# A change to a kernel

A Trainium2 kernel in raw Bass. Each change is traced through the code before it is run; then its result is given, and at the end why.

## The inputs

From the reference program:

~~~python
D_MODEL = 1024
BATCH = 1
SEQ = 512
DEPTH = 1
N_META = 16
BLOCK = 128
N_PAD = BLOCK - N_META
EPS = 1e-6
N_BRANCH = 4
SB_DIM = 64
SB_HEADS = D_MODEL // 128
SB_W = SB_HEADS * SB_DIM
RET_QK = 64
RET_V = 128
RET_HEADS = D_MODEL // 256
RET_QK_W = RET_HEADS * RET_QK
RET_V_W = RET_HEADS * RET_V
RW_DIM = 64
RW_HEADS = D_MODEL // 128
RW_W = RW_HEADS * RW_DIM
RW_W_LORA = 64
RW_A_LORA = 64
RW_V_LORA = 32
RW_G_LORA = 128
RW_IN = 3 * RW_W + RW_W_LORA + RW_A_LORA + RW_G_LORA
RW_LN_EPS = 64e-5
SW_DIM = 64
SW_QH = D_MODEL // 128
SW_KVH = SW_QH // 4
SW_G = SW_QH // SW_KVH
SW_Q_W = SW_QH * SW_DIM
SW_KV_W = SW_KVH * SW_DIM
WINDOW = 128
D_FF = 4 * D_MODEL
IN_SIZES = (SB_W, SB_W, SB_W,
            RET_QK_W, RET_QK_W, RET_V_W, RET_V_W,
            RW_IN,
            SW_Q_W, SW_KV_W, SW_KV_W,
            N_BRANCH * D_MODEL)
N_IN = 3 * SB_W + 2 * RET_QK_W + 2 * RET_V_W + RW_IN + SW_Q_W + 2 * SW_KV_W + N_BRANCH * D_MODEL
def setup_inputs(seed: int = 0) -> dict:
    key = jax.random.key(seed)
    keys = list(jax.random.split(key, 40))
    f32 = jnp.float32
    D = D_MODEL
    def nrm(shape, scale):
        return jax.random.normal(keys.pop(), shape, f32) * scale
    def gain(shape):
        return 1.0 + nrm(shape, 0.05)
    return {
        'x': nrm((BATCH, SEQ, D), 1.0),
        'meta': nrm((N_META, D), 1.0),
        'norm1_g': gain((DEPTH, D)),
        'w_in': nrm((DEPTH, D, N_IN), D ** -0.5),
        'rw_mu': jax.random.uniform(keys.pop(), (DEPTH, RW_IN), f32),
        'rw_w0': jax.random.uniform(keys.pop(), (DEPTH, RW_W), f32, -6.0, -1.0),
        'rw_w2': nrm((DEPTH, RW_W_LORA, RW_W), 0.5 * RW_W_LORA ** -0.5),
        'rw_a0': nrm((DEPTH, RW_W), 0.5),
        'rw_a2': nrm((DEPTH, RW_A_LORA, RW_W), 0.5 * RW_A_LORA ** -0.5),
        'rw_g2': nrm((DEPTH, RW_G_LORA, RW_W), RW_G_LORA ** -0.5),
        'rw_kk': 1.0 + nrm((DEPTH, RW_W), 0.1),
        'rw_ka': 1.0 + nrm((DEPTH, RW_W), 0.1),
        'rw_rk': nrm((DEPTH, RW_HEADS, RW_DIM), 0.1),
        'rw_ln_g': gain((DEPTH, RW_W)),
        'rw_ln_b': nrm((DEPTH, RW_W), 0.02),
        'rw_v0': nrm((DEPTH - 1, RW_W), 0.5),
        'rw_v1': nrm((DEPTH - 1, D, RW_V_LORA), D ** -0.5),
        'rw_v2': nrm((DEPTH - 1, RW_V_LORA, RW_W), 0.5 * RW_V_LORA ** -0.5),
        'sw_qn_g': gain((DEPTH, SW_DIM)),
        'sw_kn_g': gain((DEPTH, SW_DIM)),
        'sw_sink': nrm((DEPTH, SW_QH), 0.5),
        'p_sb': nrm((DEPTH, SB_W, D), SB_W ** -0.5),
        'p_ret': nrm((DEPTH, RET_V_W, D), RET_V_W ** -0.5),
        'p_rw': nrm((DEPTH, RW_W, D), RW_W ** -0.5),
        'p_sw': nrm((DEPTH, SW_Q_W, D), SW_Q_W ** -0.5),
        'w_o': nrm((DEPTH, D, D), D ** -0.5),
        'norm2_g': gain((DEPTH, D)),
        'w_up': nrm((DEPTH, D, D_FF), D ** -0.5),
        'w_down': nrm((DEPTH, D_FF, D), 0.5 * D_FF ** -0.5),
    }
def setup_inputs(seed=0):
    import zlib
    import numpy as np
    out = dict(_drawn_inputs(seed))
    spreads = {}
    factors = {'rw_w2': 8.0,
     'rw_kk': 2.827,
     'rw_ln_g': 4.39,
     'rw_ln_b': 8.0,
     'sw_qn_g': 8.0,
     'sw_kn_g': 8.0,
     'sw_sink': 8.0,
     'norm2_g': 2.855}
    for name, (base, spread) in spreads.items():
        noise = np.random.default_rng([zlib.crc32(name.encode()), seed]).standard_normal(out[name].shape)
        drawn = base * np.exp(spread * noise) if base else spread * noise
        out[name] = __import__('jax').numpy.asarray(drawn.astype(out[name].dtype))
    for name, factor in factors.items():
        out[name] = (out[name] * factor).astype(out[name].dtype)
    return out
~~~

## The kernel

This version passes the check below. Parts that the changes do not touch are left out, as marked.

~~~python
from contextlib import ExitStack
import numpy as np
import concourse.bass as bass
from concourse import mybir
ALU = mybir.AluOpType
ACT = mybir.ActivationFunctionType
AX = mybir.AxisListType
F32 = mybir.dt.float32
F32R = mybir.dt.float32r
P = 128
D = 1024
KD = D // P
T = 512
NB = T // P
N_META = 16
MB = 32
L = MB + T
# ... lines 18 to 21 left out
HD = 64
SBH = 8
# ... lines 24 to 38 left out
SB_E = 3
# ... lines 40 to 154 left out
CONST_AT, _o = {}, 0
for _k, _v in CONSTS.items():
    CONST_AT[_k] = (_o, _v.shape[1])
# ... lines 158 to 166 left out
SBUF_BASE, SBUF_END, LINE = 16512, 229248, 128
def build(nc, x, meta, weights, lora, consts, params, gain, out):
    with ExitStack() as ctx:
        cursor = [SBUF_BASE]
        def place(name, shape, dt=F32, at=None):
            size = 4 * int(np.prod(shape[1:]))
            size = (size + LINE - 1) // LINE * LINE
            if at is None:
                at = cursor
            t = nc.alloc_sbuf_tensor_at(name, shape, dt, offset=at[0])
            at[0] += size
            assert at[0] <= SBUF_END, (name, at[0])
            return t
# ... lines 180 to 196 left out
        at = [region]
# ... lines 198 to 204 left out
        at = [region]
        sb_q = place("sb_q", [P, 4, T], at=at)
        sb_k = place("sb_k", [P, 4, L], at=at)
# ... lines 208 to 213 left out
        SG = place("rw_sig_g", [P, L], at=at)
# ... lines 215 to 218 left out
        WA = place("rw_wa", [P, L], at=at)
# ... lines 220 to 222 left out
        at = [mix_at]
# ... lines 224 to 235 left out
        at = [max(at[0], prep_end)]
        stage = place("stage", [P, 2, L], at=at)
        at = [mix_at]
        post = {k: place("rwp_" + k, [P, T], at=at) for k in ("sq", "rs", "bon")}
        top = SBUF_END - 4 * (2 * T + KD * T + KD * T + 2 * 4 * T)
        at = [top + 4 * 2 * T]
        gate_t = place("gate_t", [P, KD, T], at=at)
        merged = place("merged", [P, KD, T], at=at)
# ... lines 244 to 250 stand in the diff
        sb_vm = place("sb_vm", [MB, T], at=at)
        sb_kmd = place("sb_kmd", [P, 4, P], at=at)
        sb_vmd = place("sb_vmd", [P, SBH, HD], at=at)
        sb_e0 = place("sb_e0", [P, SB_N], at=at)
        sb_s_lo = place("sb_s_lo", [P, SB_N], F32R, at=[at[0]])
        sb_s = place("sb_s", [P, SB_N], at=at)
        sb_cs_lo = place("sb_cs_lo", [P, SBW[1] + SBW[2]], F32R, at=[at[0]])
        sb_cs = place("sb_cs", [P, SBW[1] + SBW[2]], at=at)
        sb_cs_hi = place("sb_cs_hi", [P, SBW[1] + SBW[2]], F32R, at=at)
# ... lines 260 to 265 stand in the diff
        assert at[0] >= sb_end_at, (at[0], sb_end_at)
        ret_in_at = at[0]
        sb_e1_at = [ret_in_at]
        sb_e = [sb_e0] + [place(f"sb_e{i}", [P, SB_N], at=sb_e1_at) for i in range(1, SB_E)]
        assert sb_e1_at[0] <= top
# ... lines 271 to 273 left out
        assert at[0] <= top
        at = [region]
        rg = place("ret_g", [P, 4, T], at=at)
        ro_at = at[0]
        ro = place("ret_o", [P, RETH, T], at=at)
        rth = place("ret_th", [P, 4, T], at=[ro_at])
# ... lines 280 to 286 left out
        at = [region]
# ... lines 288 to 294 left out
        at = [max(at[0], ret_end)]
        dq = place("sw_q", [P, 4, T], at=at)
        dk = place("sw_k", [P, L], at=at)
        dv = place("sw_v", [P, NB, P], at=at)
        assert at[0] <= ret_in_at
        dk2 = place("sw_k2", [P, 2, L], at=[ret_in_at])
        table_at = SBUF_BASE + 4 * CONST_AT["rw_mask"][0]
        assert [k for k in CONSTS][3:6] == ["rw_mask", "levels", "scan_keep"] and \
            CONST_AT["suffix"][0] - CONST_AT["rw_mask"][0] >= 2 * L
        dsq = place("sw_sq", [P, 2, L], at=[table_at])
        assert at[0] <= top
        at = [region]
# ... lines 307 to 313 left out
        pst = ctx.enter_context(nc.psum_tensor("pst", [P, 8, 512], F32))
        def scratch(name, shape):
            return nc.dram_tensor("wait_" + name, shape, F32).ap()
        spill = {"rgate": scratch("gate", (P, KD, T)), "bq": scratch("ret_q", (P, 2, T)),
                 "bk": scratch("ret_k", (P, 2, L)), "bv": scratch("ret_v", (P, NB, T)),
                 "bvm": scratch("ret_vm", (MB, T)), "bg": scratch("ret_g", (P, 4, T)),
                 "dq": scratch("sw_q", (P, 4, T)), "dk": scratch("sw_k", (P, L)),
                 "dv": scratch("sw_v", (P, NB, P)), "dvm": scratch("sw_vm", (MB, P))}
# ... lines 322 to 327 stand in the diff
        hi_ready = sem("hi_ready")
        lo_ready = sem("lo_ready")
# ... lines 330 to 335 left out
        hhi_ready = sem("hhi_ready")
        hlo_ready = sem("hlo_ready")
# ... lines 338 to 344 stand in the diff
        lg_ready, e_ready, rw_elem = sem("lg_ready"), sem("e_ready"), sem("rw_elem")
        tok_done, tok_act, tok_dve = sem("tok_done"), sem("tok_act"), sem("tok_dve")
# ... lines 347 to 365 left out
        ret_g_in, ret_v_in = sem("ret_g_in"), sem("ret_v_in")
        out_done = sem("out_done")
# ... lines 368 to 374 stand in the diff
            sem("z_done"), sem("z_ln"), sem("z_sp"), sem("z_spm"), sem("z_arg"),
# ... lines 376 to 388 stand in the diff
        ysw_ready = sem("ysw_ready")
# ... lines 390 to 394 left out
        def C(name, lo=0, hi=None, rows=P):
            a, n = CONST_AT[name]
# ... lines 397 to 407 left out
        def halves(row):
            return row.rearrange("p (a b) -> p a b", a=2)
# ... lines 410 to 412 left out
        def h_parts(b):
            if b == NB:
                return [(pst[:, 1, 0:KD * MB].rearrange("p (k c) -> p k c", k=KD), (slice(0, KD), slice(0, MB)), 3)]
            cols, n = slice(MB + P * b, MB + P * b + P), [1, 4, 6, 8][b]
            return [(pst[:, h_bank(b, i), :].rearrange("p (k c) -> p k c", k=4), (slice(4 * i, 4 * i + 4), cols), n + i)
# ... lines 418 to 422 left out
        def emptied(n):
# ... lines 424 to 428 left out
            if kind == "down":
                half, (c, kk) = a, b
# ... lines 431 to 437 stand in the diff
            return [(slice(CH * i, CH * i + CH), MB + P * (b - 1) + CH * i, CH) for i in range(2)]
# ... lines 439 to 445 left out
        def all_out(kind, job):
            return emptied(JOB_NO[job])
# ... lines 448 to 582 left out
        def _(pool):
# ... lines 584 to 597 left out
            def sb_values():
                pool.wait_ge(pool_step, 1)
                pool.wait_ge(*emptied(JOB_NO[("av", 1, 0)]))
                for h in range(SBH):
                    q = MB * (h % 4)
                    pool.dma_start(sb_vmd[q:q + MB, h, :], sb_vm[:, HD * h:HD * h + HD]).then_inc(sb_vmd_ready, 16)
# ... lines 604 to 606 left out
            def sb_mask(h):
                pool.wait_ge(z_sp, 2 * h + 1)
                keep_later(sb_s[:, 0:P].unsqueeze(1), 1).then_inc(z_spm, 1)
                pool.wait_ge(z_sp, 2 * h + 2)
                keep_later(sb_s[:, T:T + P].unsqueeze(1), 1)
                keep_later(diag23(sb_s), 2).then_inc(z_spm, 1)
            def sb_amask(h):
                e = sb_e[h % SB_E]
                pool.wait_ge(z_a, 2 * h + 2)
# ... lines 616 to 671 left out
        def _(act):
            steps = [0]
            def link(ins):
                ins.then_inc(act_step, 1)
                steps[0] += 1
                act.wait_ge(act_step, steps[0])
# ... lines 678 to 692 left out
            def token_scale(b):
# ... lines 694 to 697 left out
                A(rs0[0:r, b:b + 1], rs0[0:r, b:b + 1], ACT.Exp, scale=-0.5).then_inc(rs_ready, 1)
# ... lines 699 to 716 left out
            act.wait_ge(par_ready, 4)
            def c_copy(i):
# ... lines 719 to 722 left out
                A(halves(cbuf[:, i % 3, 1:L + 1]), pair(job_slot(n)), ACT.Copy).then_inc(c_copied, 1)
                after_job(n)
            def rw_prep(t):
# ... lines 726 to 739 left out
                A(tt["E1"][:], tt["LG"][:], ACT.Exp).then_inc(e_ready, 1)
                A(tt["E2"][:], tt["LGX"][:], ACT.Exp).then_inc(e_ready, 1)
                A(tt["E3"][:], tt["LG"][:], ACT.Exp, scale=-1.0).then_inc(e_ready, 1)
# ... lines 743 to 746 left out
                A(tt["RN"][:], tt["RN"][:], ACT.Exp, scale=-0.5, bias=float(10 * np.log(2.0))).then_inc(rn_ready, 1)
# ... lines 748 to 759 left out
            def spill_job(n):
# ... lines 761 to 765 left out
                func, scale, rows, to = ACT.Copy, 1.0, P, spill[kind]
# ... lines 767 to 770 left out
                else:
                    n_ = T
                    if kind == "rgate":
                        func, scale, dst = ACT.Tanh, 0.5, to[:, b, :]
                    elif kind in ("bv", "dv"):
                        n_ = 2 * P if kind == "bv" else P
                        cols = slice(n_ * a, n_ * a + n_)
                        if b:
                            dst = to[:, b - 1, cols]
                        else:
                            rows, dst = MB, spill[kind + "m"][:, cols]
                    else:
                        dst = to[:, a, :]
                    src, buf_in = one[0:rows, 0:n_], buf[0:rows, 0:n_]
                A(buf_in, src, func, scale=scale).then_inc(spill_copied, 1)
# ... lines 786 to 788 left out
            def reload_early():
                act.wait_ge(yl_ready, 4)
# ... lines 791 to 796 stand in the diff
                act.dma_start(rq[:], spill["bq"]).then_inc(ret_qk_in, 16)
                act.dma_start(rvm[:], spill["bvm"]).then_inc(ret_qk_in, 16)
                act.dma_start(rg[:], spill["bg"]).then_inc(ret_g_in, 16)
                act.dma_start(rv[:], spill["bv"]).then_inc(ret_v_in, 16)
                for tile, name in ((dq, "dq"), (dk, "dk"), (dv, "dv")):
                    act.dma_start(tile[:], spill[name]).then_inc(sw_in, 16)
            def job(n):
# ... lines 804 to 806 left out
                if kind in ("aq", "ak", "gate", "up") + SPILLED:
# ... lines 808 to 811 left out
                if kind == "aq":
                    A(sb_q[:, a, :], one, ACT.Copy, scale=float(HD) ** -0.5).then_inc(job_out[kind], 1)
                elif kind == "ak":
                    A(halves(sb_k[:, a, :]), two, ACT.Copy).then_inc(job_out[kind], 1)
                elif kind == "gate":
# ... lines 817 to 819 left out
                    if b % 4 == 3:
                        use_tables("exp_and_others")
                        act.wait_ge(job_out[kind], i + 1)
                        A(gate_t[:, b - 3:b + 1], gate_t[:, b - 3:b + 1], ACT.Tanh, scale=0.5).then_inc(gate_tanh, 1)
# ... lines 824 to 835 left out
            def sb_meta(grp):
                act.wait_ge(zm_done, grp + 1)
                link(A(sb_em[:], pst[:, 7, :], ACT.Abs))
# ... lines 839 to 851 stand in the diff
                e0, e1 = sb_pieces(sb_e[h % SB_E])
                act.wait_ge(z_done, 2 * h + 1)
# ... lines 854 to 863 stand in the diff
                act.wait_ge(z_spm, 2 * h + 2)
                A(sb_s_hi[1][:], sb_s[:, T:SB_N], ACT.Copy).then_inc(s_hi, 1)
                act.wait_ge(cs_ready, h + 1)
                A(sb_cs_hi[:], sb_cs[:], ACT.Copy).then_inc(cs_split, 1)
            def sb_arg(h):
                e0, e1 = sb_pieces(sb_e[h % SB_E])
# ... lines 870 to 876 stand in the diff
            def sb_end(grp):
                for t in (2 * grp, 2 * grp + 1):
                    act.wait_ge(o_done, t + 1)
                    if t == 0:
                        assert PIECES[piece[0]][0] >= y_free(BRANCH_SB)
                        act.wait_ge(dense_done, y_free(BRANCH_SB))
                    A(y_hi[:, t, :], pst[:, 1 + 2 * (t % 2), :], ACT.Copy).then_inc(yh_ready, 1)
# ... lines 884 to 890 stand in the diff
                    act.wait_ge(ro_done, b)
                    A(ro[:, :, P * (b - 1):P * b], pst[:, 7 if b % 2 else 1, :].rearrange("p (h i) -> p h i", h=RETH),
# ... lines 893 to 898 left out
            def ret_norm(h):
                act.wait_ge(rss_done, h + 1)
                link(A(rsq[:, h % 2, :], pst[:, 4 + h % 2, :], ACT.Ln, scale=-1.0 / P, bias=EPS))
                A(rsq[:, h % 2, :], rsq[:, h % 2, :], ACT.Exp, scale=-0.5).then_inc(rrs_ready, 1)
                act.wait_ge(ry_ready, h + 1)
                if h == 0:
                    assert PIECES[piece[0]][0] >= y_free(BRANCH_RET)
                    act.wait_ge(dense_done, y_free(BRANCH_RET))
                A(y_hi[:, h, :], ro[:, h, :], ACT.Copy).then_inc(yh_ready, 1)
            def sw_square(i):
# ... lines 909 to 911 left out
                if i >= 2:
                    act.wait_ge(dn_ready, i - 1)
                A(dsq[:, i % 2, 0:n], src, ACT.Square).then_inc(dsq_ready, 1)
            def sw_norm(i):
                sq = dsq[:, i % 2, 0:T if i else L]
                act.wait_ge(dss_done, i + 1)
# ... lines 918 to 922 left out
                A(sq, sq, ACT.Exp, scale=-0.5).then_inc(drs_ready, 1)
            def sw_keys():
                act.wait_ge(dn_ready, 1)
                act.wait_ge(ro_done, NB)
                for kv in range(2):
                    own, other = slice(HD * kv, HD * kv + HD), slice(HD - HD * kv, P - HD * kv)
                    act.dma_start(dk2[other, kv, :], dk[own, :]).then_inc(dk2_in, 16)
# ... lines 930 to 933 left out
            def sw_probs(i):
                st = dst_[:, i % 2]
                act.wait_ge(dmx_ready, i + 1)
                A(st[:, 2, :], st[:, 2, :], ACT.Exp).then_inc(dexp_ready, 1)
# ... lines 938 to 944 left out
            def sw_out(i):
                b, kv = i // 2, i % 2
                act.wait_ge(do_done, i + 1)
                o = pst[:, 6, P:3 * P].rearrange("p (t q) -> p t q", t=2)
                if i < YSW_STEPS:
                    A(ysw[:, 2 * kv:2 * kv + 2, P * b:P * b + P], o, ACT.Copy).then_inc(ysw_ready, 1)
# ... lines 951 to 954 left out
                A(y_hi[:, 2 * kv:2 * kv + 2, P * b:P * b + P], o, ACT.Copy).then_inc(yh_ready, 1)
# ... lines 956 to 963 left out
            def merge_tile(k):
# ... lines 965 to 967 left out
                A(x_hi[:, k, :], merged[:, k, :], ACT.Copy, scale=0.5).then_inc(m_hi, 1)
            def norm2(b):
                if b == 0:
                    act.wait_ge(m_lo, KD)
                act.wait_ge(*all_out("wo", ("wo", 3, b)))
                link(A(h2n[:, b, :], x2[:, b, :], ACT.Square, accum_out=ss2[:, 0, b:b + 1]))
                link(A(ss2[:, 1, b:b + 1], ss2[:, 0, b:b + 1], ACT.Ln, scale=1.0 / D, bias=EPS))
                A(ss2[:, 1, b:b + 1], ss2[:, 1, b:b + 1], ACT.Exp, scale=-0.5).then_inc(rs2_ready, 1)
            def norm2_turn(b):
                for k in range(KD):
                    if k % 4 == 0:
                        act.wait_ge(h2t_done, 2 * b + k // 4 + 1)
                    A(x_hi[:, k, P * b:P * b + P], norm2_psum(b, k), ACT.Copy, scale=PAR("norm2_g", k))\
                        .then_inc(h2hi_ready, 1)
# ... lines 982 to 990 stand in the diff
            nc.scalar.preload_act_table_set("exp_and_others")
            pieces(RW_PREP_FILL[1])
            for b, (n, c0) in enumerate(rw_blocks):
# ... lines 994 to 1000 left out
                for l in range(levels_of[b]):
                    for g in range(2 if l else 0):
                        act.wait_ge(c1_done[g], level0[b] - b + l)
                        for to, at_, hs, bank in by_parity(b, g):
                            last = A(C1[to, hs, 0:m], two(pst[at_, bank, 0:128])[:, :, 0:m], ACT.Copy)
# ... lines 1006 to 1032 left out
            for t in range(4):
                act.wait_ge(postv_done, t + 1)
                link(A(post["rs"][:], pst[:, 7 - 4 * (t % 2), :], ACT.Ln, scale=1.0 / HD, bias=RW_LN_EPS))
                A(post["rs"][:], post["rs"][:], ACT.Exp, scale=-0.5).then_inc(postr_ready, 1)
# ... lines 1037 to 1047 left out
        def _(dve):
            steps = [0]
            def link(ins):
                ins.then_inc(dve_step, 1)
                steps[0] += 1
                dve.wait_ge(dve_step, steps[0])
# ... lines 1054 to 1077 left out
            V.tensor_scalar(half_wa[:], par[:, a:a + 8], 0.5, None, ALU.mult).then_inc(par_ready, 1)
            a, _ = PARAM_AT["rw_ka"]
            V.tensor_scalar(one_minus_ka[:], par[:, a:a + 4], -1.0, 1.0, ALU.mult, ALU.add).then_inc(par_ready, 1)
            V.tensor_scalar(gain_q[:], PAR("qn", 0), float(HD) ** -0.5, None, ALU.mult).then_inc(par_ready, 1)
            V.memset(cbuf[:, :, 0:1], 0.0).then_inc(par_ready, 1)
            def c_mix(i, dst):
                dve.wait_ge(c_copied, i + 1)
                cur = cbuf[:, i % 3, 1:L + 1]
                link(V.tensor_tensor(cdif[:], cbuf[:, i % 3, 0:L], cur, ALU.subtract))
                V.scalar_tensor_tensor(out=dst, in0=cdif[:], scalar=PAR("rw_mu", PHASE_C[i][1]), in1=cur,
                                       op0=ALU.mult, op1=ALU.add).then_inc(c_mixed, 1)
# ... lines 1089 to 1096 stand in the diff
                c_mix(2 + 3 * t, kt)
                V.tensor_scalar(KKR, kt, PAR("rw_kk", t), None, ALU.mult).then_inc(kkr_ready, 1)
# ... lines 1099 to 1103 left out
                link(V.tensor_scalar(LAM, LAM, 1.0, -0.5 * float(np.exp(-0.5)), ALU.add, ALU.mult))
                link(V.tensor_tensor_scan(LG, C("scan_keep"), LAM, 0.0, ALU.mult, ALU.add))
                V.tensor_tensor(LGX, LG, LAM, ALU.subtract).then_inc(lg_ready, 1)
                dve.wait_ge(lora_act, 2 * t + 2)
                link(V.tensor_scalar(AA, AA, 1.0, 0.5, ALU.add, ALU.mult))
                link(V.tensor_scalar(T1, AA, PAR("rw_ka", t), one_minus_ka[:, t:t + 1], ALU.mult, ALU.add))
                link(V.tensor_tensor(kt, kt, T1, ALU.mult))
# ... lines 1111 to 1113 left out
                V.tensor_scalar(halves(RN), pst[:, 4:6, 0:HL], 1e-24, None, ALU.max).then_inc(kkclamped, 1)
# ... lines 1115 to 1134 left out
            def job(n):
# ... lines 1136 to 1147 left out
                elif kind == "proj":
# ... lines 1149 to 1152 left out
                    if a == br_order[0]:
                        V.scalar_tensor_tensor(out=merged[:, b, :], in0=gate_t[:, b, :], scalar=1.0, in1=one,
                                               op0=ALU.add, op1=ALU.mult).then_inc(job_out[kind], 1)
                    else:
                        link(V.scalar_tensor_tensor(out=one, in0=gate_t[:, b, :], scalar=1.0, in1=one,
                                                    op0=ALU.add, op1=ALU.mult))
                        V.tensor_tensor(merged[:, b, :], one, merged[:, b, :], ALU.add).then_inc(job_out[kind], 1)
                elif kind == "wo":
                    dve.wait_ge(x2_in, 16)
                    dst = x2[:, b, 2 * P * a:2 * P * a + 2 * P]
                    V.tensor_tensor(dst, pst[:, 2 * s, 0:2 * P], dst, ALU.add).then_inc(job_out[kind], 1)
                elif kind == "up":
# ... lines 1165 to 1167 left out
                    link(V.tensor_tensor(q, r, r, ALU.mult))
                    dve.wait_ge(u_hi_ready, i + 1)
                    V.tensor_tensor(u_lo[:, b, :], q, u_hi[:, b, :].bitcast(F32), ALU.subtract).then_inc(u_lo_ready, 1)
                elif kind == "down":
                    c, kk = b
                    if kk == FH // 2 - 1:
                        dve.wait_ge(dense_done, n + 1)
                        for blk in range(NB):
                            dst = x2[:, blk, T * c:T * c + T]
                            V.tensor_tensor(dst, pst[:, down_bank(c, blk), :], dst, ALU.add)\
                                .then_inc(job_out["down"], 1)
            def sb_keys():
                dve.wait_ge(zeros_ready, 3)
                dve.wait_ge(*all_out("ak", ("ak", 3, 0)))
# ... lines 1182 to 1188 stand in the diff
                                       op1=ALU.add).then_inc(zm_sp, 1)
            def sb_soft(h):
                e = sb_e[h % SB_E]
                dve.wait_ge(z_ln, 2 * h + 1)
# ... lines 1193 to 1205 stand in the diff
                link(V.tensor_tensor(cs2[:, P:], s2[:, P:], s3, ALU.add))
                V.tensor_tensor(cs1[:, P:], s1[:, P:], cs2, ALU.add).then_inc(cs_ready, 1)
                dve.wait_ge(cs_ready, h + 1)
                dve.wait_ge(s_hi, 2 * h + 3)
                V.tensor_tensor(sb_s_lo[:, T:SB_N], sb_s[:, T:SB_N], sb_s_hi[1][:].bitcast(F32), ALU.subtract)\
# ... lines 1211 to 1218 left out
            def ret_gate():
                dve.wait_ge(ret_qk_in, 48)
                for t in range(2):
                    V.tensor_tensor(rqd[:, t, :].rearrange("p (b i) -> p b i", b=NB),
# ... lines 1223 to 1229 stand in the diff
                dve.wait_ge(rkt_done, b + 1)
                V.tensor_tensor(rkd[0:n], pst[0:n, 4, 0:2 * P].rearrange("p (h d) -> p h d", h=RETH),
# ... lines 1232 to 1239 left out
            def ret_out(b):
                if b < NB:
# ... lines 1242 to 1246 left out
                    for h in range(RETH):
                        r = slice(HD * (h % 2), HD * (h % 2) + HD)
                        V.scalar_tensor_tensor(out=rsz[r, h, :], in0=rsz[r, h, :], scalar=RET_CHUNK_DECAY[h],
                                               in1=pst[r, 4, 2 * P + P * (h // 2):3 * P + P * (h // 2)],
                                               op0=ALU.mult, op1=ALU.add).then_inc(rstate, 1)
                    dve.wait_ge(rstate, 4 * b + 4)
            def ret_norm(h):
                y = ro[:, h, :]
                dve.wait_ge(rrs_ready, h + 1)
                link(V.tensor_tensor(y, y, rsq[:, h % 2, :], ALU.mult))
                V.scalar_tensor_tensor(out=y, in0=y, scalar=0.5, in1=rg[:, h, :], op0=ALU.mult, op1=ALU.mult)\
# ... lines 1258 to 1260 left out
            def sw_norm(i):
                dve.wait_ge(drs_ready, i + 1)
                y = dq[:, i - 1, :] if i else dk[:]
                V.scalar_tensor_tensor(out=y, in0=y, scalar=gain_q[:] if i else PAR("kn", 0),
                                       in1=dsq[:, i % 2, 0:T if i else L], op0=ALU.mult, op1=ALU.mult)\
                    .then_inc(dn_ready, 1)
            def sw_keys():
                dve.wait_ge(dn_ready, 1)
# ... lines 1269 to 1275 stand in the diff
                st, sc = dst_[:, i % 2], dsc[:, i % 2]
                if i >= 2:
                    dve.wait_ge(dpt_done, i - 1)
                dve.wait_ge(ds_done, i + 1)
                for j in range(4):
                    slope = 2.0 ** (-8.0 * (4 * kv + j + 1) / SWH)
                    V.scalar_tensor_tensor(out=sc[:, j, MB:w], in0=C("sw_bias", MB if b else MB + P, MB + 2 * P),
                                           scalar=slope, in1=pst[:, 4 + j % 2, 2 * P * (j // 2):2 * P * (j // 2) + w - MB],
                                           op0=ALU.mult, op1=ALU.add)
                for par_ in range(2):
                    last = V.tensor_tensor(sc[:, par_:4:2, 0:MB],
                                           pst[:, 6 + par_, 0:2 * MB].rearrange("p (h m) -> p h m", h=2),
                                           C("sw_bias", 0, MB).unsqueeze(1).broadcast_to([P, 2, MB]), ALU.add)
                last.then_inc(ds_read, 1)
                dve.wait_ge(ds_read, i + 1)
                sink = par[:, PARAM_AT["sink"][0] + 4 * kv:PARAM_AT["sink"][0] + 4 * kv + 4]
                link(V.tensor_reduce(st[:, 0, :], sc[:, :, 0:w], AX.X, ALU.max))
                link(V.tensor_tensor(st[:, 0, :], st[:, 0, :], sink, ALU.max))
                link(V.tensor_scalar(st[:, 0, :], st[:, 0, :], -1.0, None, ALU.mult))
                V.tensor_tensor(st[:, 2, :], st[:, 0, :], sink, ALU.add).then_inc(dmx_ready, 1)
# ... lines 1296 to 1310 left out
            def sw_out(i):
                b, kv = i // 2, i % 2
# ... lines 1313 to 1338 left out
            for b, (n, c0) in enumerate(rw_blocks):
# ... lines 1340 to 1383 left out
                for g in range(2):
                    ts = slice(2 * g, 2 * g + 2)
                    for ci, (_, col, _) in enumerate(chunks_of(b)):
                        c = 2 * b - 1 + ci if b else 0
                        bank = 4 + 2 * g + ci
# ... lines 1389 to 1402 left out
                for ci in range(2):
# ... lines 1404 to 1411 left out
                    V.tensor_tensor(nxt, nxt, NG[:, ci], ALU.add).then_inc(q_ready, 1)
                    dve.wait_ge(q_ready, c + 1)
            def post_center(t):
                dve.wait_ge(post_done, 3 * t + 1)
                V.scalar_tensor_tensor(out=KR[:, t, 0, MB:L], in0=pst[:, 4 - 3 * (t % 2), :], scalar=-1.0 / HD,
                                       in1=KR[:, t, 0, MB:L], op0=ALU.mult, op1=ALU.add).then_inc(postc_ready, 1)
# ... lines 1418 to 1441 left out
        def _(pe):
# ... lines 1443 to 1500 left out
            feature_job(PHASE_C[0], ALL, 1, 2)
# ... lines 1502 to 1508 stand in the diff
                    pe.wait_ge(lora_act, 2 * t)
                for i in range(2):
                    last = M(pst[:, 4 + i, 0:HL], w2[:, P * t:P * t + P], WA[0:HD, HL * i:HL * i + HL],
                             start=True, stop=True)
                last.then_inc(lora_done, 1)
                for i in range(2):
                    last = M(pst[:, 6 + i, 0:HL], a2[:, P * t:P * t + P], WA[HD:P, HL * i:HL * i + HL],
# ... lines 1516 to 1538 left out
            def job(n, part, parts):
# ... lines 1540 to 1590 left out
                elif kind == "down":
# ... lines 1592 to 1597 left out
                    for j in range(2):
                        f = 2 * kk + j
                        ws = slice(T * j, T * j + T)
                        for blk in range(NB):
# ... lines 1602 to 1604 left out
                            toks = slice(P * blk, P * blk + P)
# ... lines 1606 to 1608 left out
                    last.then_inc(dense_done, 1)
            def sb_rows(h):
# ... lines 1611 to 1631 stand in the diff
                grp, j = h // 4, h % 4
                o = 2 * P + 3 * MB - MB * j
                suffix, ones, meta_rows = sb_mask_r[:, 0:P], sb_mask_r[:, P:2 * P], sb_mask_r[:, o:o + P]
                def add(kb, first, mask, values):
                    bank, c = SB_AT[kb]
                    return M(pst[:, bank, c + first:c + SBW[kb]], mask, values, start=False, stop=True,
                             skip_group_check=True)
                def add_meta(first, values):
                    return M(pst[:, 7, first:T], meta_rows, values, start=False, stop=True, skip_group_check=True)
                def add_own(part, half):
                    def s(kb):
                        c = SB_COL[kb] - (0 if part else T * half)
                        return (sb_s_lo if part else sb_s_hi[half])[:, c:c + SBW[kb]]
                    if half == 0:
                        add(0, 0, suffix, s(0))
# ... lines 1647 to 1666 left out
                add(0, P, ones, sb_cs_lo[:, 0:SBW[1]]).then_inc(z_arg, 1)
                add(1, P, ones, sb_cs_lo[:, SBW[1]:]).then_inc(z_arg, 1)
# ... lines 1669 to 1672 left out
            def sb_o(h):
# ... lines 1674 to 1679 left out
                if h == 1:
                    pe.wait_ge(*all_out("av", ("av", 1, NB)))
                bank = 1 + 2 * (t % 2)
# ... lines 1683 to 1688 left out
            def sb_end(grp):
                pe.wait_ge(sb_vmd_ready, 16 * SBH)
# ... lines 1691 to 1714 left out
            def ret_out(b):
# ... lines 1716 to 1725 left out
                if b:
                    pe.wait_ge(rsc_ready, 2 * b)
                    if b == 1:
                        pe.wait_ge(rqd_ready, 2)
# ... lines 1730 to 1739 left out
            def sw_sum(i):
                pe.wait_ge(dsq_ready, i + 1)
                if i:
                    pe.wait_ge(drs_ready, i)
# ... lines 1744 to 1748 left out
                last.then_inc(dss_done, 1)
            def sw_scores(i):
                b, kv = i // 2, i % 2
# ... lines 1752 to 1758 stand in the diff
                w = 2 * P if b else P
                for j in range(4):
                    h = 4 * kv + j
                    r = slice(HD * (h % 2), HD * (h % 2) + HD)
                    o = 2 * P * (j // 2)
                    M(pst[:, 4 + j % 2, o:o + w], dq[r, h // 2, P * b:P * b + P],
                      dk2[r, kv, MB + P * (b + 1) - w:MB + P * (b + 1)], start=True, stop=True)
                if i >= 2:
                    pe.wait_ge(ysw_ready, i - 1)
                for j in range(4):
                    h = 4 * kv + j
                    r = slice(HD * (h % 2), HD * (h % 2) + HD)
                    last = M(pst[:, 6 + j % 2, MB * (j // 2):MB * (j // 2) + MB], dq[r, h // 2, P * b:P * b + P],
                             dk2[r, kv, 0:MB], start=True, stop=True)
                last.then_inc(ds_done, 1)
            def sw_turn(i):
                b = i // 2
                pe.wait_ge(dp_ready, i + 1)
                own = MB + (P if b else 0)
# ... lines 1778 to 1788 left out
            def sw_out(i):
                b, kv = i // 2, i % 2
# ... lines 1791 to 1806 left out
                for t in range(2):
                    for par_ in range(2):
                        last = M(o[par_][:, t], dvmd[:, kv, 2 * t + par_, :], dpmt[:, i % 2, :], start=False, stop=True,
                                 skip_group_check=True)
# ... lines 1811 to 1832 left out
            for b, (n, c0) in enumerate(rw_blocks):
# ... lines 1834 to 1924 left out
                for ci, (_, col, _) in enumerate(chunks):
# ... lines 1926 to 1934 left out
                    if ci == 0:
                        for t in range(4):
                            for own in range(2):
                                for cj, (rows, _, _) in enumerate(chunks):
                                    for par_ in range(2):
                                        h = 2 * t + par_
                                        dst = pst[HD * par_:HD * par_ + HD, 6 + cj, CH * t:CH * t + CH]
                                        if own:
                                            last = M(dst, FK[rows, h, 1, :], AM[rows, h, 3, :], start=False, stop=True,
                                                     skip_group_check=True)
                                        else:
                                            M(dst, VT[rows, HD * h:HD * h + HD], AM[rows, h, 1, :], start=(t == 0),
                                              stop=True, skip_group_check=True)
                        last.then_inc(yi_done, 1)
                        pe.wait_ge(yi_done, b)
                    for t in range(4):
                        for par_ in range(2):
                            r = slice(HD * par_, HD * par_ + HD)
                            last = M(pst[r, 6 + ci, CH * t:CH * t + CH], QQ[r, c % 2, t, :], KR[r, t, 1, col:col + CH],
# ... lines 1954 to 1960 stand in the diff
            for t in range(4):
# ... lines 1962 to 1964 left out
                M(pst[:, 6, :], g2[:, P * t:P * t + P], SG[:, MB:L], start=True, stop=True).then_inc(post_done, 1)
# ... lines 1966 to 2002 left out
~~~

## The check

Each version is built for the chip and then run in the instruction-level simulator with its race detector on. The run must end, and the outputs must be finite and agree with the reference within bounds. A version can fail by a data race, a semaphore race, a deadlock, NaN or inf, wrong values, a read of memory that it has not written, or a refusal by the build. The simulator fills memory that was never written with NaN and refuses most reads of bytes that still belong to an earlier tile.

## Change 1, to the kernel above

~~~diff
--- before.py
+++ after.py
@@ -244,7 +244,7 @@
         y_hi = place("y_hi", [P, 4, T], F32R, at=at)
         y_lo = place("y_lo", [P, 4, T], F32R, at=at)
         SBW = [T, T - P, T - 2 * P, T - 3 * P]
-        SB_COL = [0, T, 2 * T - P, 3 * T - 3 * P]
+        SB_COL = [0, T, 2 * T, 2 * T - P]
         SB_N = sum(SBW)
         at = [sb_at]
         sb_v = place("sb_v", [P, NB, T], at=at)
@@ -260,6 +260,10 @@
         sb_em = place("sb_em", [P, T], at=at)
         sb_sm = place("sb_sm", [P, T], at=at)
         sb_end_at = at[0]
+        at = [SBUF_BASE + 4 * CONST_AT["rw_mask"][0]]
+        sb_qx = place("sb_qx", [P, 2, T - P], at=at)
+        sb_kx = [place("sb_kx0", [P, 2 * P], at=at), place("sb_kx1", [P, 2 * P], at=[top + 4 * (SB_N - T)])]
+        assert at[0] <= SBUF_BASE + 4 * CONST_AT["suffix"][0] and SB_N - T + 2 * P <= 2 * T
         sb_s_hi = [place("sb_s_hi0", [P, T], F32R, at=lor_at), place("sb_s_hi1", [P, SB_N - T], F32R, at=[top])]
         assert lor_at[0] <= lor_end and SB_N - T <= 2 * T
         at = [top - 4 * (2 * T + 2 * L + T)]
@@ -322,6 +326,7 @@
         def sem(name):
             return ctx.enter_context(nc.semaphore(name))
         const_in, table_in = sem("const_in"), sem("table_in")
+        swap_in = [sem(f"swap_in{i}") for i in range(2)]
         xb_in = [sem(f"xb_in{b}") for b in range(NB)]
         x_in = sem("x_in")
         raw_in = [sem(f"raw_in{i}") for i in range(RAW_SLOTS)]
@@ -338,7 +343,7 @@
         par_ready = sem("par_ready")
         zeros_ready = sem("zeros_ready")
         c_copied, c_mixed = sem("c_copied"), sem("c_mixed")
-        mix_tanh, sg_ready = sem("mix_tanh"), sem("sg_ready")
+        tanh_done = sem("tanh_done")
         lora_done, lora_act = sem("lora_done"), sem("lora_act")
         kkr_ready, kksq_ready, kksum_done, kkclamped, rn_ready = (
             sem("kkr_ready"), sem("kksq_ready"), sem("kksum_done"), sem("kkclamped"), sem("rn_ready"))
@@ -368,7 +373,7 @@
         job_out = {k: sem(k + "_out") for k in
                    ("aq", "ak", "av", "gate", "proj", "wo", "up", "down")}
         gate_tanh = sem("gate_tanh")
-        sb_kmd_ready, sb_vmd_ready = sem("sb_kmd_ready"), sem("sb_vmd_ready")
+        keys_copied, sb_vmd_ready = sem("keys_copied"), sem("sb_vmd_ready")
         zm_done, zm_ln, zm_sp, zm_arg, zm_a = (
             sem("zm_done"), sem("zm_ln"), sem("zm_sp"), sem("zm_arg"), sem("zm_a"))
         z_done, z_ln, z_sp, z_spm, z_arg, z_a, z_am, o_done = (
@@ -376,13 +381,13 @@
             sem("z_a"), sem("z_am"), sem("o_done"))
         sb_used = sem("sb_used")
         s_hi, s_lo, cs_ready, cs_split = sem("s_hi"), sem("s_lo"), sem("cs_ready"), sem("cs_split")
-        rg_tanh, rqd_ready = sem("rg_tanh"), sem("rqd_ready")
+        rqd_ready = sem("rqd_ready")
         rkt_done, rkd_ready, rs_done, rsc_ready, rkv_done, rstate, ro_done, ro_ready = (
             sem("rkt_done"), sem("rkd_ready"), sem("rs_done"), sem("rsc_ready"), sem("rkv_done"), sem("rstate"),
             sem("ro_done"), sem("ro_ready"))
         rsq_ready, rss_done, rrs_ready, ry_ready = sem("rsq_ready"), sem("rss_done"), sem("rrs_ready"), sem("ry_ready")
-        dsq_ready, dss_done, drs_ready, dn_ready, dk2_own, dk2_in = (
-            sem("dsq_ready"), sem("dss_done"), sem("drs_ready"), sem("dn_ready"), sem("dk2_own"), sem("dk2_in"))
+        dsq_ready, dss_done, drs_ready, dn_ready, dk2_in = (
+            sem("dsq_ready"), sem("dss_done"), sem("drs_ready"), sem("dn_ready"), sem("dk2_in"))
         ds_done, ds_read, dmx_ready, dexp_ready, dp_ready, dpt_done, dpt_act, dpt_dve, do_done = (
             sem("ds_done"), sem("ds_read"), sem("dmx_ready"), sem("dexp_ready"), sem("dp_ready"), sem("dpt_done"),
             sem("dpt_act"), sem("dpt_dve"), sem("do_done"))
@@ -431,7 +436,8 @@
                 return job_out["down"], 4 * (2 * half + c) + 4
             return job_out[kind], kind_no(n) + 1
         def diag23(tile):
-            return tile[:, SB_COL[2] - P:SB_N].rearrange("p (a b) -> p a b", a=2)[:, :, P:2 * P]
+            return tile[:, SB_COL[3]:SB_COL[3] + 2 * P].rearrange("p (a b) -> p a b", a=2)
+        sb_rest = pst[:, 5:7, :].rearrange("p a b -> p (a b)")[:, 0:SB_N - T]
         def chunks_of(b):
             if b == 0:
                 return [(slice(0, MB), 0, MB)]
@@ -791,6 +797,9 @@
                 for i in range(2):
                     act.wait_ge(spill_out[i], 16 * (len(SPILL_NO) // 2))
                 act.dma_start(gate_t[:], spill["rgate"]).then_inc(gates_in, 16)
+                act.wait_ge(*all_out("aq", ("aq", 3, 0)))
+                swap_halves(0)
+                swap_halves(1)
             def reload_late():
                 act.wait_ge(yl_ready, 8)
                 act.dma_start(rk[:], spill["bk"]).then_inc(ret_qk_in, 16)
@@ -839,13 +848,18 @@
                 link(A(sb_em[:], sb_em[:], ACT.Exp, scale=-1.0))
                 A(sb_em[:], sb_em[:], ACT.Ln, bias=1.0).then_inc(zm_ln, 1)
             def sb_pieces(tile):
-                return tile[:, 0:T], tile[:, T:SB_N].rearrange("p (a b) -> p a b", a=2)
+                return tile[:, 0:T], tile[:, T:SB_N]
             def sb_prep():
                 high(UNIT_NO[units_of(("av", 1, 0))[-1]] + 1)
                 act.wait_ge(yl_ready, 4)
                 A(sb_mask_r[:, 0:P], C("suffix"), ACT.Copy)
                 A(sb_mask_r[:, P:2 * P], C("neg_ones"), ACT.Copy)
                 A(sb_mask_r[:, 2 * P:], C("carry_meta"), ACT.Copy).then_inc(s_hi, 1)
+            def swap_halves(t):
+                for to, at_ in ((slice(0, HD), slice(HD, P)), (slice(HD, P), slice(0, HD))):
+                    act.dma_start(sb_kx[t % 2][to, :].rearrange("p (a b) -> p a b", a=2),
+                                  sb_k[at_, t, MB:].rearrange("p (a b) -> p a b", a=2)[:, :, P:2 * P]).then_inc(swap_in[t % 2], 16)
+                    act.dma_start(sb_qx[to, t % 2, :], sb_q[at_, t, P:T]).then_inc(swap_in[t % 2], 16)
             def sb_z(h):
                 if h >= SB_E:
                     act.wait_ge(sb_used, (h - SB_E) // 2 + 1)
@@ -854,10 +868,12 @@
                 link(A(e0, pst[:, 4, :], ACT.Abs))
                 A(e0, e0, ACT.Exp, scale=-1.0)
                 act.wait_ge(z_done, 2 * h + 2)
-                link(A(e1, pst[:, 5:7, 0:3 * P], ACT.Abs))
+                link(A(e1, sb_rest, ACT.Abs))
                 A(e0, e0, ACT.Ln, bias=1.0).then_inc(z_ln, 1)
                 link(A(e1, e1, ACT.Exp, scale=-1.0))
                 A(e1, e1, ACT.Ln, bias=1.0).then_inc(z_ln, 1)
+                if h in (1, 3):
+                    swap_halves((h + 3) // 2)
             def sb_sums(h):
                 act.wait_ge(z_spm, 2 * h + 1)
                 A(sb_s_hi[0][:], sb_s[:, 0:T], ACT.Copy).then_inc(s_hi, 1)
@@ -870,7 +886,7 @@
                 act.wait_ge(z_arg, 2 * h + 1)
                 A(e0, pst[:, 4, :], ACT.Exp).then_inc(z_a, 1)
                 act.wait_ge(z_arg, 2 * h + 2)
-                A(e1, pst[:, 5:7, 0:3 * P], ACT.Exp).then_inc(z_a, 1)
+                A(e1, sb_rest, ACT.Exp).then_inc(z_a, 1)
                 if h % 4 == 3:
                     act.wait_ge(zm_arg, h // 4 + 1)
                     A(sb_em[:], pst[:, 7, :], ACT.Exp).then_inc(zm_a, 1)
@@ -884,7 +900,7 @@
             def ret_gate():
                 use_tables("exp_and_others")
                 act.wait_ge(ret_g_in, 16)
-                A(rth[:], rg[:], ACT.Tanh, scale=0.5).then_inc(rg_tanh, 1)
+                A(rth[:], rg[:], ACT.Tanh, scale=0.5).then_inc(tanh_done, 1)
                 use_tables("natural_log_exp_and_others")
             def ret_out(b):
                 if b:
@@ -982,9 +998,9 @@
             c_copy(0)
             c_copy(1)
             act.wait_ge(c_mixed, 1)
-            A(WA[0:HD, :], WA[0:HD, :], ACT.Tanh).then_inc(mix_tanh, 1)
+            A(WA[0:HD, :], WA[0:HD, :], ACT.Tanh).then_inc(tanh_done, 1)
             act.wait_ge(c_mixed, 2)
-            A(SG[:], SG[:], ACT.Tanh, scale=0.5).then_inc(mix_tanh, 1)
+            A(SG[:], SG[:], ACT.Tanh, scale=0.5).then_inc(tanh_done, 1)
             act.wait_ge(par_ready, 3)
             for t in range(4):
                 rw_prep(t)
@@ -1089,8 +1105,8 @@
                 dve.wait_ge(c_mixed, i + 1)
             c_mix(0, WA[:])
             c_mix(1, SG[:])
-            dve.wait_ge(mix_tanh, 2)
-            V.tensor_scalar(SG[:], SG[:], 1.0, 0.5, ALU.add, ALU.mult).then_inc(sg_ready, 1)
+            dve.wait_ge(tanh_done, 2)
+            V.tensor_scalar(SG[:], SG[:], 1.0, 0.5, ALU.add, ALU.mult).then_inc(par_ready, 1)
             for t in range(4):
                 LAM, AA, LG, LGX, KKR, T1, SQ, RN, BB, E1, E2, E3 = (tt[k][:] for k in tmp_names)
                 kt, rt = KH[:, t, :], KR[:, t, 1, :]
@@ -1182,7 +1198,7 @@
                 for h in range(SBH):
                     r = slice(HD * (h % 2), HD * (h % 2) + HD)
                     V.tensor_copy(sb_kmd[r, h // 2, MB * (h % 4):MB * (h % 4) + MB], sb_k[r, h // 2, 0:MB])\
-                        .then_inc(sb_kmd_ready, 1)
+                        .then_inc(keys_copied, 1)
             def sb_meta(grp):
                 dve.wait_ge(zm_ln, grp + 1)
                 V.scalar_tensor_tensor(out=sb_sm[:], in0=pst[:, 7, :], scalar=0.0, in1=sb_em[:], op0=ALU.max,
@@ -1193,13 +1209,13 @@
                 V.scalar_tensor_tensor(out=sb_s[:, 0:T], in0=pst[:, 4, :], scalar=0.0, in1=e[:, 0:T],
                                        op0=ALU.max, op1=ALU.add).then_inc(z_sp, 1)
                 dve.wait_ge(z_ln, 2 * h + 2)
-                V.scalar_tensor_tensor(out=halves(sb_s[:, T:SB_N]), in0=pst[:, 5:7, 0:3 * P], scalar=0.0,
-                                       in1=halves(e[:, T:SB_N]), op0=ALU.max, op1=ALU.add).then_inc(z_sp, 1)
+                V.scalar_tensor_tensor(out=sb_s[:, T:SB_N], in0=sb_rest, scalar=0.0, in1=e[:, T:SB_N],
+                                       op0=ALU.max, op1=ALU.add).then_inc(z_sp, 1)
             def sb_sums(h):
                 dve.wait_ge(s_hi, 2 * h + 2)
                 V.tensor_tensor(sb_s_lo[:, 0:T], sb_s[:, 0:T], sb_s_hi[0][:].bitcast(F32), ALU.subtract).then_inc(s_lo, 1)
                 dve.wait_ge(z_spm, 2 * h + 2)
-                s1, s2, s3 = sb_s[:, SB_COL[1]:SB_COL[2]], sb_s[:, SB_COL[2]:SB_COL[3]], sb_s[:, SB_COL[3]:SB_N]
+                s1, s2, s3 = (sb_s[:, SB_COL[kb]:SB_COL[kb] + SBW[kb]] for kb in (1, 2, 3))
                 cs1, cs2 = sb_cs[:, 0:SBW[1]], sb_cs[:, SBW[1]:SBW[1] + SBW[2]]
                 V.tensor_copy(cs2[:, 0:P], s2[:, 0:P])
                 V.tensor_copy(cs1[:, 0:P], s1[:, 0:P])
@@ -1223,7 +1239,7 @@
                                     rq[:, t, :].rearrange("p (b i) -> p b i", b=NB),
                                     C("ret_qdec", P * t, P * t + P).unsqueeze(1).broadcast_to([P, NB, P]),
                                     ALU.mult).then_inc(rqd_ready, 1)
-                dve.wait_ge(rg_tanh, 1)
+                dve.wait_ge(tanh_done, 3)
                 V.scalar_tensor_tensor(out=rg[:], in0=rth[:], scalar=1.0, in1=rg[:], op0=ALU.add, op1=ALU.mult)
             def ret_scores(b):
                 n = P if b else MB
@@ -1269,7 +1285,7 @@
                 dve.wait_ge(ro_done, NB)
                 for kv in range(2):
                     own = slice(HD * kv, HD * kv + HD)
-                    V.tensor_copy(dk2[own, kv, :], dk[own, :]).then_inc(dk2_own, 1)
+                    V.tensor_copy(dk2[own, kv, :], dk[own, :]).then_inc(keys_copied, 1)
             def sw_scores(i):
                 b, kv = i // 2, i % 2
                 w = MB + (2 * P if b else P)
@@ -1502,7 +1518,7 @@
             feature_job(PHASE_C[1], ALL, 1, 2)
             def lora(t):
                 if t == 0:
-                    pe.wait_ge(mix_tanh, 1)
+                    pe.wait_ge(tanh_done, 1)
                     pe.wait_ge(table_in, 32)
                 else:
                     pe.wait_ge(kkclamped, t)
@@ -1611,21 +1627,29 @@
                 return slice(HD * (h % 2), HD * (h % 2) + HD)
             def sb_meta(grp):
                 if grp == 0:
-                    pe.wait_ge(sb_kmd_ready, SBH)
+                    pe.wait_ge(keys_copied, SBH)
                 else:
                     pe.wait_ge(zm_a, grp)
                 for t in (2 * grp, 2 * grp + 1):
                     last = M(pst[:, 7, :], sb_kmd[:, t, :], sb_q[:, t, :], start=(t == 2 * grp), stop=(t == 2 * grp + 1))
                 last.then_inc(zm_done, 1)
-            SB_AT = [(4, 0), (5, 0), (6, 0), (6, 2 * P)]
+            SB_AT = [(4, 0), (5, 0), (6, 0), (5, 3 * P)]
             def sb_z(h):
                 r = sb_rows(h)
+                t, other = h // 2, sb_rows(h + 1)
+                if h:
+                    pe.wait_ge(swap_in[t % 2], 16 * 4 * (t // 2 + 1))
                 for kb in range(NB):
                     if h and kb < 2:
                         pe.wait_ge(z_a, 2 * h - 1 + kb)
                     bank, c = SB_AT[kb]
-                    last = M(pst[:, bank, c:c + T - P * kb], sb_k[r, h // 2, MB + P * kb:MB + P * kb + P],
-                             sb_q[r, h // 2, P * kb:T], start=(kb < 3), stop=True, skip_group_check=(kb == 3))
+                    if h and kb in (1, 3):
+                        keys = sb_kx[t % 2][other, P * (kb // 2):P * (kb // 2) + P]
+                        queries = sb_qx[other, t % 2, P * (kb - 1):T - P]
+                    else:
+                        keys, queries = sb_k[r, t, MB + P * kb:MB + P * kb + P], sb_q[r, t, P * kb:T]
+                    last = M(pst[:, bank, c:c + T - P * kb], keys, queries,
+                             start=(kb < 3), stop=True, skip_group_check=(kb == 3))
                     if kb in (0, NB - 1):
                         last.then_inc(z_done, 1)
             def sb_arg(h):
@@ -1752,7 +1776,7 @@
                 if i == 0:
                     pe.wait_ge(rrs_ready, RETH)
                     pe.wait_ge(dn_ready, 5)
-                    pe.wait_ge(dk2_own, 2)
+                    pe.wait_ge(keys_copied, SBH + 2)
                     pe.wait_ge(dk2_in, 32)
                 else:
                     pe.wait_ge(ds_read, i)
@@ -1954,7 +1978,7 @@
                                      start=False, stop=True, skip_group_check=True)
                     last.then_inc(yy_done, 1)
             pe.wait_ge(yy_copied, 2 * NB)
-            pe.wait_ge(sg_ready, 1)
+            pe.wait_ge(par_ready, 5)
             def post_sum(t):
                 M(pst[:, 4 - 3 * (t % 2), :], headsum, KR[:, t, 0, MB:L], start=True, stop=True).then_inc(post_done, 1)
             post_sum(0)
~~~

### Trace

1. Hunks in order.
- `SB_COL` becomes [0, 512, 1024, 896]; `SBW` = [512, 384, 256, 128], `SB_N` = 1280.
- New `sb_qx` [P,2,384] and `sb_kx0` [P,256] at the `rw_mask` constants; `sb_kx1` at `top + 4*768`.
- New semaphores `swap_in[0..1]`.
- `mix_tanh` and `rg_tanh` merge into `tanh_done`; `sg_ready` goes into `par_ready`; `sb_kmd_ready` and `dk2_own` merge into `keys_copied`.
- `diag23` re-indexed; `sb_rest` is a flat view of banks 5 and 6.
- `reload_early` issues `swap_halves(0)` and `swap_halves(1)`.
- `sb_pieces` flat; `swap_halves` defined (four DMAs); ACT `sb_z` and `sb_arg` use `sb_rest`; swaps 2 and 3 follow heads 1 and 3.
- DVE: renamed increments, flat `sb_soft`, `s1, s2, s3` by `SBW`.
- PE: renamed waits, `SB_AT[3]` = (5, 384), `sb_z` takes blocks 1 and 3 from the swapped copies for h ≥ 1.

2. Layout. Bank 5 holds block 1 in columns 0:384 and block 3 in 384:512; bank 6 holds block 2 in 0:256. Flat, `sb_rest` has block 1 at 0, block 3 at 384, block 2 at 512, 768 columns. Adding T gives 512, 896, 1024, equal to `SB_COL[1]`, `[3]`, `[2]`. `diag23` covers 896:1152: block 3 and the first 128 columns of block 2, both diagonals. `pst` rows hold 8×512 contiguous floats, so the flat run stays inside its partition; bank 6 columns 256:512 are not read.

3. Accumulation bits. Block 3 has `start=False` in bank 5. Block 1 has `start=True` there earlier in the same head, with 128 output partitions. The Trainium skill, "PSUM — Partial Sum Buffer", states that a first matmul clears the bits of the whole bank on the quadrants written. Columns 384:512 are then clear and block 3 overwrites. Block 2's start touches bank 6 only.

4. Swap indices. `sb_k[at_, t, MB:]` has 512 columns; a=2 and `[:, :, P:2P]` select 128:256 and 384:512, key blocks 1 and 3. `P*(kb//2)` gives 0 and 128. `sb_qx` holds queries 128:512; kb=1 reads 0:384, kb=3 reads 256:384, which are queries 384:512. `other = sb_rows(h+1)` is the opposite half, where the swap put head h; for h=7 it is rows 0:64. Both operands start on one partition. Values are unchanged.

5. Space. `sb_qx` 3072 bytes plus `sb_kx0` 1024 is 1024 floats; the assert compares this with `suffix` − `rw_mask`, of which the passing code shows only ≥ 1088, which suffices. `sb_kx1` spans top+3072 to top+4096, after `sb_s_hi1` (3072 bytes) and before `gate_t` at top+4096.

6. `swap_in` counts. Each swap adds 64. Heads 1: `swap_in[0]` ≥ 64; 2, 3: `swap_in[1]` ≥ 64; 4, 5: `swap_in[0]` ≥ 128; 6, 7: `swap_in[1]` ≥ 128. Can swap 2 fill the count of swap 0? It is issued after ACT `wait_ge(z_done, 4)`, raised by head 1's last matmul, which follows PE's wait for 64. Matmuls complete in program order (the Trainium skill, "TensorE: Matmul & The Clock Gate"), so slot 0 is also no longer read. Swap 3 follows `z_done` ≥ 8 likewise. No cycle: head 4 waits for a swap issued after head 1.

7. Sources of the swaps. Swaps read `sb_q` and `sb_k`, written by ACT jobs. The only new wait is `all_out("aq", ("aq", 3, 0))`, that is `job_out["aq"]` ≥ 4. It covers `sb_q`. `sb_k[:, 0]` and `sb_k[:, 1]` increment `job_out["ak"]`, and a DMA issued from ACT does not wait for earlier ACT copies to complete. The order rests on the `ak` jobs 0 and 1 preceding `aq` 3 on ACT, or on the `spill_out` waits covering later ACT copies. The job order is left out. Swaps 2 and 3 follow `z_done`, which follows PE's `keys_copied` ≥ 8, after `all_out("ak", ("ak", 3, 0))`. The placement of `reload_early` relative to `aq` 3 is also left out; a wait before that job would hang.

8. Overwritten constants. The swaps write over `rw_mask`, `levels` and perhaps `scan_keep`. `act.wait_ge(yl_ready, 4)` opens `reload_early`, after the RW branch's output, which depends on those readers. `dsq` later writes the same bytes; it follows `sw_in`, issued after `yl_ready` ≥ 8, after the SB output and all `sb_z` reads. `sb_kx1` lies in the 2T area above `top`, whose earlier user is left out; `sb_s_hi1` shares that area.

9. Row tiles in one bank. Blocks 0 and 2 use rows r, blocks 1 and 3 rows `other`. Banks 4 and 6 take r; bank 5 takes only `other` within `sb_z`. For h=0 all use r. Across heads, bank 5 is rewritten after `z_a` ≥ 2h, past ACT's read. No two row tiles share a bank at once.

10. `tanh_done`. All three increments come from ACT in program order; thresholds 1, 2, 3 name one increment each.

11. `keys_copied`. Eight DVE increments in `sb_keys`, two in `sw_keys`. PE waits for 8, then 10. `sw_keys` follows `dn_ready`, which needs the reload after `yl_ready` ≥ 8, so SB comes first. One engine increments, so the counts are unambiguous.

12. `par_ready`. Four printed DVE increments, and ACT's `wait_ge(par_ready, 4)` before `c_copy` agrees with a total of 4. The fifth follows `tanh_done` ≥ 2, which follows `c_mixed`, `c_copied` and so the wait for 4. ACT's later wait for 3 is already covered by its wait for 4. PE's 5 means the `SG` update, provided no further increment lies in the omitted lines.

13. Semaphore count: two added, and `mix_tanh`, `sg_ready`, `rg_tanh`, `dk2_own` net three removed, so the total falls by one.

14. DVE neighbours. `sb_sums` reads `s1..s3` after `z_spm` ≥ 2h+2; `s3` is 896:1024 with width 128, matching `cs2[:, P:]`. `add_own` uses `SB_COL[kb] − T` and `SB_AT`, consistent with step 2. The SBUF-to-SBUF DMAs are plain fp32 copies, legal from ACT, and their later dims stay inside the row.

15. Weighing. No printed line shows a fault. The riskiest new access is swap 0 and 1 reading `sb_k` with a wait on `aq` only; it is closed by `act.wait_ge(*all_out("aq", ("aq", 3, 0)))` if the key jobs precede that job, which is not printed. A data race there is the alternative. The forecast is a pass.

Verdict before the run: it passes the check (chance of passing: 62 in 100).

### Result

The version passed the check. It also gave the right result on a Trainium2 chip.

## Why change 1 passed

A near version failed with a data race:

~~~text
PsumBankConflict: PSUM bank conflict (core 0): PE WRITE(pst) and the earlier PE WRITE(pst) both use PSUM bank 5, partitions 0-31, and nothing orders them: the earlier instruction is PE instruction #3861 and engine PE is only synchronized with PE instructions through #3857. PSUM collision: two Tensor Engine matmuls from different row tiles (stationary operands at SBUF partitions 0 and 64, tiling mode 64x128) write the same PSUM bank quadrant (partitions 0-127 and 0-127) without ordering. The PE array runs different row tiles of one tiling mode concurrently; on trn2 this is NRT error 1004 (PSUM_COLLISION) at 4 or more fp32 columns per matmul and silently wrong sums at 1-2 columns.
[cut]
~~~

From that version to this one:

~~~diff
--- before.py
+++ after.py
@@ -858,5 +858,6 @@
             def swap_halves(t):
                 for to, at_ in ((slice(0, HD), slice(HD, P)), (slice(HD, P), slice(0, HD))):
-                    act.dma_start(sb_kx[t % 2][to, :], sb_k[at_, t, MB + P:MB + 3 * P]).then_inc(swap_in[t % 2], 16)
+                    act.dma_start(sb_kx[t % 2][to, :].rearrange("p (a b) -> p a b", a=2),
+                                  sb_k[at_, t, MB:].rearrange("p (a b) -> p a b", a=2)[:, :, P:2 * P]).then_inc(swap_in[t % 2], 16)
                     act.dma_start(sb_qx[to, t % 2, :], sb_q[at_, t, P:T]).then_inc(swap_in[t % 2], 16)
             def sb_z(h):
@@ -1643,6 +1644,6 @@
                         pe.wait_ge(z_a, 2 * h - 1 + kb)
                     bank, c = SB_AT[kb]
-                    if h and kb in (1, 2):
-                        keys = sb_kx[t % 2][other, P * (kb - 1):P * kb]
+                    if h and kb in (1, 3):
+                        keys = sb_kx[t % 2][other, P * (kb // 2):P * (kb // 2) + P]
                         queries = sb_qx[other, t % 2, P * (kb - 1):T - P]
                     else:
~~~

The most fragile place is PE `sb_z`, which for h ≥ 1 mixes two row tiles within one head: blocks 0 and 2 read rows `r`, the swapped blocks read rows `other`. The Trainium skill, "PSUM — Partial Sum Buffer", states that different row tiles cannot write one bank at the same time and that software must order them. `SB_AT = [(4, 0), (5, 0), (6, 0), (5, 3 * P)]` puts blocks 1 and 3 in bank 5, and `if h and kb in (1, 3):` sends both through `other`. Within `sb_z` each bank then sees one row tile per head. Between heads, `pe.wait_ge(z_a, 2 * h - 1 + kb)` at kb = 1 waits for 2h, the previous head's ScalarE read of `sb_rest`.

The near version had `if h and kb in (1, 2):`. With block 3 at (5, 384), block 1 wrote bank 5 from `other` and block 3 from `r`, and no wait stands before kb = 3. Its message reports two PE writes to bank 5 from stationary operands at partitions 0 and 64, unordered. These match blocks 1 and 3 of one head, and the diff above, which puts both blocks on `other`, is the whole difference from the passing version. The skill and the message both give error 1004 for this on trn2; no chip run of that version is shown. Before the change all four blocks used `r`.

The trace in hindsight. Step 9 decided it: "bank 5 takes only `other` within `sb_z`" is the property that the near version lacked. The last step ranked the `sb_k` reads of swaps 0 and 1 as riskiest, not this bank.

Steps 7, 8, 11 and 12 rested partly on left-out lines: the job order, the place of `reload_early`, the earlier users of the reused bytes, further `par_ready` increments. The pass settles them for this build: the asserts held, nothing hung, and the detector reported no race between the swaps and the `ak` copies. The line that gives that order is still not printed. The chip result was also right.

To carry over. When a change moves a matmul's operands to another partition half, list for each PSUM bank the start partition of every matmul that writes it. Two different row tiles of one tiling mode in one bank quadrant need a semaphore wait or an explicit drain between them, or separate banks.
